# A change to a kernel

A Trainium2 kernel in raw Bass. Each change is traced through the code before it is run; then its result is given, and at the end why.

## The inputs

From the reference program:

~~~python
D_MODEL = 1024
BATCH = 1
SEQ = 256
DEPTH = 1
HEAD_DIM = 64
N_FOX_HEADS = 8
N_DSA_HEADS = 8
N_IDX_HEADS = 4
IDX_DIM = 64
TOPK_MAX = 256
Q_BLOCK = 128
N_BUCKETS = 32
MAX_DISTANCE = 128
D_FF = 4 * D_MODEL
EPS = 1e-6
FOX_W = N_FOX_HEADS * HEAD_DIM
DSA_W = N_DSA_HEADS * HEAD_DIM
SPLIT_SIZES = [
    FOX_W, FOX_W, FOX_W,
    N_FOX_HEADS,
    DSA_W, DSA_W, DSA_W,
    N_IDX_HEADS * IDX_DIM,
    IDX_DIM,
    N_IDX_HEADS,
    D_MODEL, D_MODEL,
]
D_IN = int(sum(SPLIT_SIZES))
SPLIT_POINTS = [int(v) for v in np.cumsum(SPLIT_SIZES)[:-1]]
DEPTH_2 = 2
CHUNK = 64
MEM_LEN = 256
N_A_LAYERS = DEPTH_2 // 2
N_B_LAYERS = DEPTH_2 - N_A_LAYERS
MEM_HEADS = 4
MEM_HEAD_DIM = 64
MEM_W = MEM_HEADS * MEM_HEAD_DIM
MAIN_W = D_MODEL - MEM_W
CONV_W = MAIN_W
CONV_K = 3
DIFF_HEAD_DIM = 64
DIFF_HEADS = MAIN_W // (2 * DIFF_HEAD_DIM)
DIFF_QK = DIFF_HEADS * DIFF_HEAD_DIM
ROPE_DIM = DIFF_HEAD_DIM // 4
ROPE_THETA = 500000.0
D_FF_2 = 4 * D_MODEL
SUBLN_EPS = 1e-5
def setup_inputs(seed=0):
    out = dict(first_inputs(seed))
    for name, value in second_inputs(seed + 1).items():
        if name != "x":
            out[name + "_2"] = value
    return out
def setup_inputs(seed=0):
    import zlib
    import numpy as np
    out = dict(_drawn_inputs(seed))
    spreads = {}
    factors = {'g_norm1': 3.106,
     'b_forget': 4.674,
     'g_norm2': 2.995,
     'norm_mlp_2': 4.221,
     'b_q_norm_2': 8.0,
     'b_lam_2': 3.909,
     'b_subln_2': 8.0,
     'kv_norm_2': 6.675,
     'k_norm_2': 8.0,
     'mem_norm_2': 8.0,
     'mem_q_norm_2': 8.0,
     'mem_k_norm_2': 8.0}
    for name, (base, spread) in spreads.items():
        noise = np.random.default_rng([zlib.crc32(name.encode()), seed]).standard_normal(out[name].shape)
        drawn = base * np.exp(spread * noise) if base else spread * noise
        out[name] = __import__('jax').numpy.asarray(drawn.astype(out[name].dtype))
    for name, factor in factors.items():
        out[name] = (out[name] * factor).astype(out[name].dtype)
    return out
~~~

## The kernel

This version passes the check below. Parts that the changes do not touch are left out, as marked.

~~~python
from contextlib import ExitStack
import numpy as np
import concourse.bass as bass
from concourse import mybir
F32 = mybir.dt.float32
F32R = mybir.dt.float32r
ALU = mybir.AluOpType
ACT = mybir.ActivationFunctionType
AX = mybir.AxisListType
P = 128
T = 256
TT = T // P
D = 1024
KT = D // P
HD = 64
# ... lines 16 to 33 left out
V_C, V_ADA, V_G1, V_G2, V_GF, V_MIX, V_MLP, V_KV, V_MEM = 0, 8, 56, 64, 72, 80, 96, 112, 120
V_CONV, V_SUBLN, V_BQ, V_K, V_MQ, V_MK = 128, 146, 147, 148, 149, 151
VEC_ROWS2 = 25
RING = 4
AHEAD = 3
# ... lines 39 to 44 stand in the diff
        cols = src.rearrange("(k p) n -> p k n", p=P)
        pieces = pieces or [(0, col, 256)]
        units.append(("N", name, [(at, cols[:, :, c:c + width]) for at, c, width in pieces], user))
    def k_unit(name, src, row, col, user=None):
        rows = src[row:row + 512, col:col + 512].rearrange("(k p) n -> p k n", p=P)
        units.append(("K", name, [(0, rows)], user))
    def mlp(name, up, down):
# ... lines 52 to 82 left out
    for c, user in ((MAIN_W, "a"), (2 * MAIN_W, "v"), (0, "v")):
# ... lines 84 to 98 left out
N_MEM, N_IDX, N_FOX, N_GF, N_DSA, N_GD, N_BR, N_OUT, N_MLP0 = 0, 4, 6, 12, 16, 22, 26, 30, 34
N_QM0, N_CONV, N_O0, N_MLP1, N_K, N_Q, N_V, N_O1, N_MLP2 = 66, 67, 76, 80, 112, 115, 119, 122, 126
N_UNITS = 158
# ... lines 102 to 114 left out
class Count:
    def __init__(self):
        self.n, self.turn, self.per = 0, None, 0
    def up(self, k=1):
        self.n += k
        return self.now()
    def now(self, off=0):
        v = self.n + off
        return v if self.turn is None else self.turn * self.per + v
    def enter(self, turn, per):
        self.turn, self.per, self.entered = turn, per, self.n
    def leave(self, turns):
        assert self.n - self.entered == self.per, (self.n - self.entered, self.per)
        self.n = self.entered + self.per * turns
        self.turn = None
def host_tables():
    t = np.arange(P)
    ident = np.eye(P, dtype=np.float32)
    ones = np.ones((P, P), np.float32)
# ... lines 134 to 138 left out
    half = 8
# ... lines 140 to 155 left out
    buckets = np.zeros((33, 384), np.float32)
    buckets[bucket, np.arange(384)] = dist >= 0
    buckets[32] = np.where(dist >= 0, 0, MASKED)
    return {"consts": consts, "chunks": chunks, "rope": rope, "buckets": buckets}
# ... lines 160 to 170 stand in the diff
            emptied[user] += 1
            order.append((user, emptied[user]))
        evac_value.append(emptied[user] if user else None)
    misc_no = {name: i for i, name in enumerate(MISC)}
    power_no = {name: i for i, name in enumerate(POWERS)}
    spread_no = {name: i for i, name in enumerate(SPREAD)}
# ... lines 177 to 183 left out
    with ctx:
        def sb(name, shape, dt=F32):
            return ctx.enter_context(nc.sbuf_tensor(name, shape, dt))
        def sem(name):
            return ctx.enter_context(nc.semaphore(name))
        w_raw = sb("w_raw", [P, RING, 2048])
        w_hi = sb("w_hi", [P, RING, 2048], F32R)
        w_lo = sb("w_lo", [P, RING, 2048], F32R)
        xT = sb("xT", [P, KT, T])
        h_hi = sb("h_hi", [P, KT, T], F32R)
        h_lo = sb("h_lo", [P, KT, T], F32R)
        u_hi = sb("u_hi", [P, KT, T], F32R)
        u_lo = sb("u_lo", [P, KT, T], F32R)
# ... lines 197 to 199 left out
        big = sb("big", [P, 16, T])
        head_bias = sb("head_bias", [P, HEADS, 384])
        idx = sb("idx", [P, 384])
        probs = sb("probs", [P, 2, 512])
        probsT = sb("probsT", [P, 2, 512])
        y_tok = sb("y_tok", [P, TT, 512])
        mem_k = sb("mem_k", [P, 2, 2, T])
        mem_v = sb("mem_v", [P, 2, TT, MEM_W])
        consts = sb("consts", [P, 4 * P])
        vec = sb("vec", [P, 2 * P])
# ... lines 210 to 216 stand in the diff
        rel = sb("rel", [P, 8])
# ... lines 218 to 229 stand in the diff
        lam_in = big[:, 9, :].rearrange("p (a d) -> p a d", a=4)
        diff_v = flat(big, 0, 6).rearrange("p (t n) -> p t n", t=TT)
        diff_q = big[:, 10:16, :]
        chunk_mask = head_bias[:, 4, :]
# ... lines 234 to 236 left out
        S_MEM, S_WI, S_MAX, S_NMAX, S_SUM, S_INV, S_DOT, S_LAM, S_NLAM = 0, 8, 16, 20, 24, 32, 36, 38, 40
        S_DMAX, S_DNMAX, S_DSUM, S_DINV, S_OSS, S_ORSTD = 44, 52, 60, 68, 76, 80
        bank = [ctx.enter_context(nc.psum_tensor(f"bank{i}", [P, 512], F32)) for i in range(8)]
        lin, acc, ps_ada, ps_misc = bank[0:2], bank[2:6], bank[6], bank[7]
# ... lines 241 to 247 stand in the diff
        hi_w, lo_w, unit_done, evac_a, evac_v = (sem(s) for s in ("hi_w", "lo_w", "unit_done", "evac_a", "evac_v"))
        fresh_ready, fresh_hi, fresh_lo = sem("fresh_ready"), sem("fresh_hi"), sem("fresh_lo")
        chain_v, chain_a, chain_g = sem("chain_v"), sem("chain_a"), sem("chain_g")
        misc_full, misc_read = sem("misc_full"), sem("misc_read")
# ... lines 252 to 257 stand in the diff
        qk_normed, rope_cos, rope_done = (sem(s) for s in ("qk_normed", "rope_cos", "rope_done"))
        f_in, f_exp, f_ln, f_ready, sel_ready, f_bc, f_copied, fox_bias = (sem(s) for s in (
            "f_in", "f_exp", "f_ln", "f_ready", "sel_ready", "f_bc", "f_copied", "fox_bias"))
        idx_mm, idx_relu, idx_added, picked, dsa_bias = (sem(s) for s in (
            "idx_mm", "idx_relu", "idx_added", "picked", "dsa_bias"))
        score_mm, score_max, exp_done, turned, turned_copied, y_turned, y_copied = (sem(s) for s in (
            "score_mm", "score_max", "exp_done", "turned", "turned_copied", "y_turned", "y_copied"))
        branch_done, half_done = sem("branch_done"), sem("half_done")
        lam_dots, lam_exp = sem("lam_dots"), sem("lam_exp")
        d_score, d_max, d_exp, mixed, d_turned, d_copied, o_copied, o_sq, o_var, o_rstd, o_scaled = (sem(s) for s in (
            "d_score", "d_max", "d_exp", "mixed", "d_turned", "d_copied", "o_copied", "o_sq", "o_var", "o_rstd", "o_scaled"))
        out_turned, out_copied = sem("out_turned"), sem("out_copied")
        CAUSAL_BLOCKS, CAUSAL_SPAN = [(0, 0, 0), (1, 0, 128), (1, 1, 256)], [(0, 128), (128, 384)]
        FULL_BLOCKS, FULL_SPAN = [(0, 0, 0), (0, 1, 128), (1, 0, 256), (1, 1, 384)], [(0, 256), (256, 512)]
        block = ctx.enter_context(nc.Block())
# ... lines 273 to 291 stand in the diff
                for n in range(n0, n0 + 6):
                    load_unit(n)
                with sp.Fori(0, MLP_LOOPS) as turn:
                    for k in range(BODY):
# ... lines 296 to 298 left out
                        at = sp.snap(turn * 1024 + (512 * step + 256 * (k % 2))) if is_up else sp.snap(turn * 2 + step)
                        free = sp.snap(turn * BODY + (n - RING + 1))
                        sp.wait_ge(lo_w, free)
                        if is_up:
                            sp.dma_start(slot_view(n, 0, 256), up_cols[:, :, bass.ds(at, 256)])\
                                .then_inc(raw_full[n % RING], 16)
                        else:
                            c0 = 512 * (k % 2)
                            sp.dma_start(w_raw[:, n % RING, :].rearrange("p (j k n) -> p j k n", j=1, k=4),
                                         down_rows[:, bass.ds(at, 1), :, c0:c0 + 512]).then_inc(raw_full[n % RING], 16)
                for n in range(n0 + 30, n0 + 32):
                    load_unit(n)
            sp.dma_start(consts[:, :], tables["consts"]).then_inc(consts_in, 16)
            sp.dma_start(mem_tok, vectors["mem"].rearrange("(t p) d -> p t d", p=P)).then_inc(mem_in, 16)
            sp.wait_ge(filled, 1)
            at = 0
            for name, count in (("c", 8), ("b_ada", 48), ("g_norm1", 8), ("g_norm2", 8), ("g_final", 8),
                                ("norm_mix", 16), ("norm_mlp", 16), ("kv_norm", 8), ("mem_norm", 8)):
                sp.dma_start(rows[at:at + count, 0:P], vectors[name].rearrange("(r p) -> r p", p=P)).then_inc(rows_in, 16)
                at += count
            sp.dma_start(rows[0:18, P:2 * P], vectors["a_conv"].rearrange("(r p) -> r p", p=P)).then_inc(rows_in, 16)
            sp.dma_start(rows[18:19, P:2 * P], vectors["b_subln"].rearrange("(r p) -> r p", p=P)).then_inc(rows_in, 16)
            at = 19
            for name, count in (("b_q_norm", 1), ("k_norm", 1), ("mem_q_norm", 2), ("mem_k_norm", 2)):
                for side in range(2):
# ... lines 324 to 357 stand in the diff
            load_mlp(N_MLP1, w["w_up"][0], w["w_down"][0])
            sp.dma_start(flat(big, 6, 9)[:, 0:2 * T + P], tables["rope"]).then_inc(late_in, 16)
            sp.dma_start(big[:, 9, :], vectors["b_lam"].partition_broadcast(P)).then_inc(late_in, 16)
            sp.dma_start(chunk_mask, tables["chunks"]).then_inc(late_in, 16)
            for n in range(N_K, N_MLP2):
                load_unit(n)
            load_mlp(N_MLP2, w["w_up"][1], w["w_down"][1])
            for tt in range(TT):
                sp.wait_ge(out_copied, 2 * tt + 2)
                sp.dma_start(out.rearrange("(t p) d -> p t d", p=P)[:, tt, :], out_tok[:, tt, :]).then_inc(y_out, 16)
            sp.wait_ge(y_out, 32)
        @block.tensor
        def _(pe):
            pairs = Count()
            def mm(dst, lhsT, rhs, start, stop):
                return pe.matmul(dst, lhsT, rhs, start=start, stop=stop, skip_group_check=True)
# ... lines 374 to 376 left out
            def start_unit(n, turn):
                pe.wait_ge(lo_w, n + 1 if turn is None else turn * BODY + (n + 1))
                if before[n]:
                    user, value = before[n]
                    pe.wait_ge(evac_a if user == "a" else evac_v, value if turn is None else turn * 4 + value)
            def product(n, hi, lo, first_tile=0, banks=None, start=True, turn=None, bank_order=False, job=None):
                start_unit(n, turn)
                banks = banks or [lin[lin_bank[n]]]
                kts, nts = (KT, 2) if units[n][0] == "N" else (4, 4)
                wh = w_hi[:, n % RING, :].rearrange("p (k n) -> p k n", k=kts)
                wl = w_lo[:, n % RING, :].rearrange("p (k n) -> p k n", k=kts)
                order = [(kt, nt) for kt in range(kts) for nt in range(nts)]
                if bank_order:
                    order = [(kt, 2 * b + i) for b in range(nts // 2) for kt in range(kts) for i in range(2)]
                for kt, nt in order:
                    if job is not None and kt % 2 == 0 and nt == 0:
                        pe.wait_ge(fresh_lo, job + kt // 2 + 1)
                    for i, (a, b) in enumerate(((wh, hi), (wh, lo), (wl, hi))):
                        last = mm(banks[nt // 2][:, (nt % 2) * T:(nt % 2) * T + T], a[:, kt, nt * P:nt * P + P],
                                  b[:, first_tile + kt, :], start and kt == 0 and nt % 2 == 0 and i == 0, kt == kts - 1 and i == 2)
                    if bank_order and kt == kts - 1 and nt == 1:
                        last.then_inc(half_done, 1)
                last.then_inc(unit_done, 1)
            def product_tok(n, hi, lo):
                start_unit(n, None)
                wh = w_hi[:, n % RING, :].rearrange("p (k n) -> p k n", k=KT)
                wl = w_lo[:, n % RING, :].rearrange("p (k n) -> p k n", k=KT)
                for kt in range(KT):
                    for tt in range(TT):
                        for i, (a, b) in enumerate(((hi, wh), (lo, wh), (hi, wl))):
                            last = mm(lin[lin_bank[n]][:, tt * T:tt * T + T], a[:, kt, tt * P:tt * P + P], b[:, kt, :],
# ... lines 408 to 420 stand in the diff
                    into_misc(f"sum{s}")
                pe.wait_ge(sq_ready, 4 * (s - 1) + q + 1)
                for i in range(2):
                    for tt in range(TT):
                        last = mm(ps_misc[:, tt:tt + 1], probs[:, q % 2, i * T + tt * P:i * T + tt * P + P], ones[:, 0:1],
                                  q == 0 and i == 0 and tt == 0, q == 3 and i == 1)
                last.then_inc(misc_full if q == 3 else sq_used, 1)
# ... lines 428 to 436 left out
            def qk_squares(name, n):
                into_misc("qk." + name)
                pe.wait_ge(evac_a, evac_value[n])
# ... lines 440 to 456 left out
            def rotate(name, src):
                into_misc("rope." + name)
                pe.wait_ge(qk_normed, qk_no["qk." + name] + 1)
                mm(ps_misc[:, :], perm, src, True, True).then_inc(misc_full, 1)
            def to_T(dst_banks, src, sem_done, wait_q=None):
# ... lines 462 to 476 left out
            def attention(name, n_pairs, q_tile, k_tile, values, blocks, span, filler):
                scores(q_tile(0), k_tile(0), span)
                for g in range(n_pairs):
# ... lines 480 to 492 left out
                    for odd in range(2):
                        pe.wait_ge(turned_copied, 2 * G + odd + 1)
                        for tt in range(TT):
                            mine = [(s, c0) for t, s, c0 in blocks if t == tt]
                            for i, (s, c0) in enumerate(mine):
                                at = (2 * odd + tt) * HD
                                last = mm(ps_misc[:, at:at + HD], probsT[:, odd, c0:c0 + P], values(2 * g + odd, s),
# ... lines 500 to 502 left out
            pe.wait_ge(rows_in, 16 * 19)
            pe.transpose(ps_misc[:, 0:P], rows[:, 0:P], ident)
            pe.transpose(ps_misc[:, P:2 * P], rows[:, P:2 * P], ident).then_inc(misc_full, 1)
# ... lines 506 to 538 stand in the diff
                if n == 5:
                    into_misc("wi")
                    pe.wait_ge(evac_a, evac_value[4])
                    for tt in range(TT):
                        last = pe.transpose(ps_misc[:, tt * P:tt * P + P], f_raw[:, tt * P:tt * P + P], ident)
                    last.then_inc(misc_full, 1)
                if n == 6:
                    pe.wait_ge(evac_a, evac_value[5])
# ... lines 547 to 553 left out
                if n == 8:
# ... lines 555 to 557 left out
                    for h in range(HEADS):
                        last = mm(acc[h // 2][:, (h % 2) * T:(h % 2) * T + T], head_bias[:, h, 0:P], f_cum, True, True)
                        if h % 2:
                            last.then_inc(f_bc, 1)
                if n == 9:
# ... lines 563 to 586 stand in the diff
            to_T(acc[0:2], y_tok, y_turned, lambda q: pe.wait_ge(branch_done, q + 1))
            pe.wait_ge(fresh_ready, J_MERGED)
            product(N_BR + 2, u_hi, u_lo, 4, acc[0:2], job=J_DSA)
            pe.wait_ge(branch_done, 4)
            product(N_BR + 3, u_hi, u_lo, 4, acc[2:4])
            for i in range(4):
                product(N_OUT + i, h_hi, h_lo, job=J_MERGED if i == 0 else None)
# ... lines 594 to 596 left out
            def mlp(n0, s, job_h, job_u):
                def up(n, turn=None, job=None):
                    product(n, h_hi, h_lo, turn=turn, job=job)
                    product(n + 1, h_hi, h_lo, turn=turn)
# ... lines 601 to 699 left out
            pe.wait_ge(evac_a, evac_value[N_V + 2])
# ... lines 701 to 730 left out
            for tt in range(TT):
                for q in range(2):
# ... lines 733 to 735 left out
                    if tt == 0 and q == 0:
                        pe.wait_ge(evac_a, emptied["a"])
# ... lines 738 to 742 left out
        def _(act):
            def link(ins):
                ins.then_inc(chain_a, 1)
                act.wait_ge(chain_a, 1)
            def split_w(n, turn=None):
# ... lines 748 to 757 stand in the diff
                if free:
                    act.wait_ge(unit_done, at(free, BODY))
                act.activation(flat(hi, tile, tile + 2), fresh[:, job % 2, :], ACT.Copy).then_inc(fresh_hi, 1)
            def evac(n, dst, func=ACT.Copy, scale=1.0):
                act.wait_ge(unit_done, n + 1)
                act.activation(dst, lin[lin_bank[n]][:, :], func, scale=scale).then_inc(evac_a, 1)
            def evac_qk(name, n, dst):
# ... lines 765 to 769 left out
                act.activation(probs[:, i % 2, :], lin[lin_bank[n]][:, :], ACT.Square).then_inc(evac_a, 1)
            def square_pair(s, q, src):
                if q >= 2:
                    act.wait_ge(sq_used, 3 * (s - 1) + q - 1)
                elif s > 1:
                    act.wait_ge(misc_full, misc_no[f"sum{s - 1}"] + 1)
                act.activation(probs[:, q % 2, :], src, ACT.Square).then_inc(sq_ready, 1)
# ... lines 777 to 792 left out
            def copy_turned(name, g, G, width):
                before_me = misc_no[f"{name}{g}"]
                for odd in range(2):
# ... lines 796 to 799 left out
                    act.activation(probsT[:, odd, 0:width], acc[2 + odd][:, 0:width], ACT.Copy).then_inc(turned_copied, 1)
# ... lines 801 to 830 left out
            act.wait_ge(misc_full, misc_no["vec"] + 1)
            act.activation(ki, lin[lin_bank[4]][:, 0:T], ACT.Copy)
            act.activation(f_raw, lin[lin_bank[4]][:, T:2 * T], ACT.Copy).then_inc(evac_a, 1)
# ... lines 834 to 837 left out
            act.activation(f_low[64:64 + HEADS, :], f_low[64:64 + HEADS, :], ACT.Ln, bias=1.0).then_inc(f_ln, 1)
# ... lines 839 to 850 left out
            for q in range(4):
                act.wait_ge(f_bc, 4)
                act.activation(head_bias[:, 2 * q:2 * q + 2, 128:384], acc[q][:, :].rearrange("p (h s) -> p h s", h=2),
                               ACT.Copy, scale=-1.0).then_inc(f_copied, 1)
            split_w(12)
            evac(9, flat(qk, 6, 8))
            for n in (10, 11):
# ... lines 858 to 860 left out
                act.activation(v_tok[:, :, c0:c0 + 256], lin[lin_bank[n]][:, :].rearrange("p (t c) -> p t c", t=TT),
                               ACT.Copy).then_inc(evac_a, 1)
# ... lines 863 to 876 left out
            for i in range(4, 6):
# ... lines 878 to 881 left out
                act.activation(v_tok[:, :, c0:c0 + 256], lin[lin_bank[n]][:, :].rearrange("p (t c) -> p t c", t=TT),
                               ACT.Copy).then_inc(evac_a, 1)
# ... lines 884 to 903 left out
            def mlp(n0, job_u, ahead=AHEAD):
                def up_step(n, step, turn=None, first=0):
# ... lines 906 to 908 left out
                    for half in range(2):
# ... lines 910 to 912 left out
                        act.wait_ge(unit_done, at(n + half + 1, BODY))
                        act.wait_ge(fresh_lo, at(job + half - 1, 4))
                        act.activation(fresh[:, half, :], lin[half][:, :], ACT.Relu).then_inc(evac_a, 1)
# ... lines 916 to 974 left out
            def evac_v_unit(i):
                act.wait_ge(unit_done, N_V + i + 1)
                act.activation(diff_v[:, :, 256 * i:256 * i + 256],
                               lin[lin_bank[N_V + i]][:, :].rearrange("p (t c) -> p t c", t=TT), ACT.Copy).then_inc(evac_a, 1)
# ... lines 979 to 997 left out
            for h in range(DIFF_HEADS):
# ... lines 999 to 1003 left out
                act.activation(probsT[:, h % 2, 0:384], ps_ada[:, 0:384], ACT.Copy).then_inc(d_copied, 1)
# ... lines 1005 to 1027 left out
        def _(pool):
# ... lines 1029 to 1032 left out
            def power(name):
                pool.wait_ge(misc_read, misc_no[name] + 1)
                at, width = root_at[name], 2 if name.startswith("sum") else 8
                pool.tensor_tensor(root[:, at:at + width], root[:, at:at + width],
                                   minus_half[:, 0:1].to_broadcast([P, width]), ALU.pow).then_inc(root_ready, 1)
            def cos_part(name, src):
                i = rope_no["rope." + name]
                pool.wait_ge(qk_normed, qk_no["qk." + name] + 1)
                if i >= 2:
                    pool.wait_ge(rope_done, i - 1)
# ... lines 1043 to 1048 stand in the diff
            pool.memset(f_cum, 0.0)
            pool.wait_ge(mem_var, 1)
            pool.tensor_tensor(stat[:, S_MEM:S_MEM + 2], stat[:, S_MEM:S_MEM + 2], minus_half[:, 0:1].to_broadcast([P, 2]),
# ... lines 1052 to 1071 stand in the diff
            pool.tensor_tensor(head_bias[:, :, 0:P], toeplitz[:, :, P:2 * P], idx[:, 0:P].unsqueeze(1).to_broadcast([P, HEADS, P]),
# ... lines 1073 to 1078 stand in the diff
                split_h(J_MERGED + q, h_lo, h_hi, 2 * q)
            def norm(s, job=None):
                power(f"sum{s}")
                if job is not None:
                    for q in range(4):
                        split_h(job + q, h_lo, h_hi, 2 * q)
# ... lines 1085 to 1129 left out
        def _(dve):
            chain = Count()
            def link(ins):
                ins.then_inc(chain_v, 1)
                dve.wait_ge(chain_v, chain.up())
            def split_w(n, turn=None):
# ... lines 1136 to 1143 stand in the diff
                from_misc(name)
                width, count = (2, D) if name.startswith("sum") else (8, HD)
                dve.tensor_scalar(root[:, root_at[name]:root_at[name] + width], ps_misc[:, 0:width], 1.0 / count, eps,
                                  ALU.mult, ALU.add).then_inc(misc_read, 1)
# ... lines 1148 to 1172 left out
            def rope_add(name, dst):
# ... lines 1174 to 1180 left out
                dve.tensor_tensor(dst, rope_sin, rope_cosines[:, i % 2, :], ALU.add).then_inc(rope_done, 1)
# ... lines 1182 to 1214 left out
            dve.tensor_copy(vec[:, :], ps_misc[:, 0:2 * P]).then_inc(misc_read, 1)
# ... lines 1216 to 1218 left out
            dve.tensor_scalar(vec[:, V_MQ:V_MQ + 2], vec[:, V_MQ:V_MQ + 2], HD ** -0.5, None, ALU.mult).then_inc(vec_ready, 1)
# ... lines 1220 to 1226 left out
            dve.wait_ge(vec_ready, 1)
            for q in range(4):
                dst = fresh_slot(J_MEM + q)
                dve.wait_ge(mem_turned, q + 1)
                for i in range(2):
                    k = 2 * q + i
# ... lines 1233 to 1245 stand in the diff
                                          op0=ALU.add, op1=ALU.mult))
            dve.wait_ge(spread_full, spread_no["sum1"] + 1)
            normed(J_H1, gs[:, 0, :], acc[0], ada[:, 0:8])
            rstd_read()
# ... lines 1250 to 1255 left out
            dve.wait_ge(evac_a, evac_value[4])
# ... lines 1257 to 1268 left out
            dve.tensor_tensor_scan(f_cum[64:64 + HEADS, :], ones[64:64 + HEADS, 0:1].to_broadcast([HEADS, T]), z, 0.0,
                                   ALU.mult, ALU.add).then_inc(f_ready, 1)
# ... lines 1271 to 1301 left out
            pick_eight()
            from_misc("row")
            dve.tensor_copy(bias_row[0:HEADS, :], ps_misc[0:HEADS, 0:384]).then_inc(misc_read, 1)
            split_w(13)
# ... lines 1306 to 1315 stand in the diff
                gate = flat(big, tile, tile + 2)
                dve.tensor_scalar(gate, gate, 0.5, 0.5, ALU.mult, ALU.add)
            for g in range(4):
                maxima(G_FOX + g, CAUSAL_SPAN, G_FOX)
                split_w(N_GF + g + AHEAD)
# ... lines 1321 to 1337 left out
            for half in range(2):
                split_w(N_BR + half + AHEAD)
                dve.wait_ge(unit_done, N_BR + half + 1)
# ... lines 1341 to 1345 left out
            for half in range(2):
                split_w(N_BR + 2 + half + AHEAD)
                dve.wait_ge(unit_done, N_BR + 2 + half + 1)
                for q in (2 * half, 2 * half + 1):
                    gate = flat(big, 8 + 2 * q, 8 + 2 * q + 2)
# ... lines 1351 to 1356 stand in the diff
                dve.wait_ge(unit_done, n + 1)
                for j in range(2):
                    k = 2 * i + j
                    last = dve.scalar_tensor_tensor(out=xT[:, k, :], in0=lin[lin_bank[n]][:, j * T:j * T + T],
                                                    scalar=ada[:, 16 + k:17 + k], in1=xT[:, k, :], op0=ALU.mult, op1=ALU.add)
# ... lines 1362 to 1370 left out
            def mlp(n0, job_u, gate=None, ahead=AHEAD):
                def up_step(n, step, turn=None):
                    at = lambda value, per: value if turn is None else turn * per + value
                    for half in range(2):
                        split_w(n + half + ahead, turn)
                        dve.wait_ge(evac_a, at(evac_value[n + half], 4))
# ... lines 1377 to 1389 left out
                for q in range(4):
                    if q % 2 == 0:
                        dve.wait_ge(half_done, halves.up())
                    else:
                        dve.wait_ge(unit_done, n0 + 30 + q // 2 + 1)
                    if gate is None:
                        pair = flat(xT, 2 * q, 2 * q + 2)
                        dve.tensor_tensor(pair, acc[q][:, :], pair, ALU.add).then_inc(xt_ready, 1)
# ... lines 1398 to 1424 left out
            def conv(i):
                n = N_CONV + 3 + i
                dve.wait_ge(unit_done, n + 1)
                dve.wait_ge(evac_a, evac_value[N_CONV + i])
                c = flat(big, 2 * i, 2 * i + 2)
                dve.tensor_tensor(c, c, lin[lin_bank[n]][:, :], ALU.mult).then_inc(evac_v, 1)
                dve.wait_ge(evac_v, evac_value[n])
# ... lines 1432 to 1449 left out
            for i in range(3):
# ... lines 1451 to 1454 left out
                dve.tensor_tensor(dst, flat(big, 6 + 2 * i, 8 + 2 * i), lin[lin_bank[n]][:, :], ALU.mult).then_inc(evac_v, 1)
                dve.drain().then_inc(fresh_ready, 1)
            def residual(n0, splits=4):
                for i in range(4):
# ... lines 1459 to 1463 left out
                    dve.tensor_tensor(pair, lin[lin_bank[n]][:, :], pair, ALU.add).then_inc(evac_v, 1)
# ... lines 1465 to 1556 left out
            def o_mean(h):
                dve.wait_ge(o_sq, h + 1)
                at = 2 * (h % 2)
                dve.tensor_scalar(stat[:, S_ORSTD + at:S_ORSTD + at + 2], stat[:, S_OSS + at:S_OSS + at + 2], 1.0 / (2 * HD),
                                  SUBLN_EPS, ALU.mult, ALU.add).then_inc(o_var, 1)
# ... lines 1562 to 1568 left out
            def o_take(h):
# ... lines 1570 to 1572 left out
                dve.tensor_scalar(dst, ps_misc[:, 0:T], vec[:, V_SUBLN:V_SUBLN + 1], None, ALU.mult).then_inc(misc_read, 1)
# ... lines 1574 to 1625 left out
~~~

## The check

Each version is built for the chip and then run in the instruction-level simulator with its race detector on. The run must end, and the outputs must be finite and agree with the reference within bounds. A version can fail by a data race, a semaphore race, a deadlock, NaN or inf, wrong values, a read of memory that it has not written, or a refusal by the build. The simulator fills memory that was never written with NaN and refuses most reads of bytes that still belong to an earlier tile.

## Change 1, to the kernel above

~~~diff
--- before.py
+++ after.py
@@ -39,6 +39,19 @@
 FF_STEPS = FF // 512
 MLP_LOOPS = 3
 BODY = 8
+ADA_UNITS = 24
+ADA_FIRST = 8
+ADA_VECTOR = (0, 2, 4, 6)
+def plan_loads():
+    order = [("w", 0), ("a", 0), ("w", 1), ("a", 1), ("a", 2), ("w", 2), ("a", 3), ("a", 4), ("w", 3), ("a", 5), ("a", 6),
+             ("a", 7), ("w", 4)]
+    a = ADA_FIRST
+    for n in range(5, N_UNITS):
+        order.append(("w", n))
+        if a < ADA_UNITS and n % 5 != 4:
+            order.append(("a", a))
+            a += 1
+    return order
 def plan_units(w):
     units = []
     def n_unit(name, src, col, user, pieces=None):
@@ -160,11 +173,15 @@
 def two_blocks(nc, x, w, vectors, tables, out):
     units = plan_units(w)
     assert len(units) == N_UNITS
-    raw_value, lin_bank, before, evac_value = [], [], [], []
-    slot_count, emptied, order = [0] * RING, {"a": 0, "v": 0}, []
-    for n, (_, _, pieces, user) in enumerate(units):
-        slot_count[n % RING] += 16 * len(pieces)
-        raw_value.append(slot_count[n % RING])
+    loads = plan_loads()
+    slot_of, value_of, slot_count = {}, {}, [0] * RING
+    for i, (kind, n) in enumerate(loads):
+        slot_count[i % RING] += 16 * (len(units[n][2]) if kind == "w" else 1)
+        slot_of[kind, n], value_of[kind, n] = i % RING, slot_count[i % RING]
+    assert all(slot_of["w", n] == n % RING for n in range(N_MLP0, N_UNITS))
+    lin_bank, before, evac_value = [], [], []
+    emptied, order = {"a": 0, "v": 0}, []
+    for n, (_, _, _, user) in enumerate(units):
         lin_bank.append(len(order) % 2 if user else None)
         before.append(order[-2] if user and len(order) >= 2 else None)
         if user:
@@ -210,7 +227,7 @@
         ada = sb("ada", [P, 48])
         gs = sb("gs", [P, 2, KT])
         root = sb("root", [P, root_columns])
-        f_low = sb("f_low", [P, T])
+        ada_late = sb("ada_late", [P, 2, T])
         stat = sb("stat", [P, 96])
         top8 = sb("top8", [P, 2, 8])
         minus_half = sb("minus_half", [P, 1])
@@ -218,12 +235,12 @@
         def flat(t, a, b):
             return t[:, a:b, :].rearrange("p a n -> p (a n)")
         ident, ones, heads2, causal = (consts[:, i * P:i * P + P] for i in range(4))
-        ada_ring = [big[:, 8 * s:8 * s + 8, :] for s in range(2)]
+        ada_part = [big[:, a, :] for a in range(ADA_FIRST)] + [ada_late[:, a % 2, :] for a in range(ADA_FIRST, ADA_UNITS)]
         mem_tok = flat(qk, 0, 8).rearrange("p (t n) -> p t n", t=TT)
         x_tok = flat(head_bias, 0, HEADS)[:, 0:TT * D].rearrange("p (t n) -> p t n", t=TT)
         out_tok = x_tok
         qi, ki = v_tok[:, 0, :].rearrange("p (a n) -> p a n", a=2), v_tok[:, 1, 0:T]
-        f_cum, rows, f_raw = y_tok[:, 0, 0:T], y_tok[:, 0, T:2 * T], y_tok[:, 1, 0:T]
+        f_cum, rows, f_raw, f_low = y_tok[:, 0, 0:T], y_tok[:, 0, T:2 * T], y_tok[:, 1, 0:T], y_tok[:, 1, T:2 * T]
         buckets, bias_row = probsT[:, 0, 0:384], probsT[:, 1, 0:384]
         toeplitz = big[:, 8:16, :]
         cosT, sinT, perm = big[:, 6, :], big[:, 7, :], big[:, 8, 0:P]
@@ -241,7 +258,6 @@
         SKEW = 384 + 1
         bias_dram = nc.dram_tensor("bias_rows", (HEADS, P * SKEW), F32, kind="Internal").ap()
         raw_full = [sem(f"raw_full{s}") for s in range(RING)]
-        ada_full = [sem(f"ada_full{s}") for s in range(2)]
         consts_in, rows_in, mem_in, x_in, small_in = (sem(s) for s in (
             "consts_in", "rows_in", "mem_in", "x_in", "small_in"))
         bias_out, bias_in, late_in, y_out = (sem(s) for s in ("bias_out", "bias_in", "late_in", "y_out"))
@@ -252,6 +268,7 @@
         filled, vec_ready = sem("filled"), sem("vec_ready")
         mem_sq, mem_var, mem_rstd, mem_scaled, mem_turned = (sem(s) for s in (
             "mem_sq", "mem_var", "mem_rstd", "mem_scaled", "mem_turned"))
+        ada_mul_v, ada_mul_g = sem("ada_mul_v"), sem("ada_mul_g")
         ada_done, ada_ready, x_turned = sem("ada_done"), sem("ada_ready"), sem("x_turned")
         xt_ready, sq_ready, sq_used, root_ready, spread_full, spread_read = (sem(s) for s in (
             "xt_ready", "sq_ready", "sq_used", "root_ready", "spread_full", "spread_read"))
@@ -273,19 +290,34 @@
         @block.sync
         def _(sp):
             def slot_view(n, at, width):
+                slot = w_raw[:, slot_of["w", n], :]
                 if units[n][0] == "N":
-                    return w_raw[:, n % RING, :].rearrange("p (k n) -> p k n", k=KT)[:, :, at:at + width]
-                return w_raw[:, n % RING, :].rearrange("p (k n) -> p k n", k=4)
+                    return slot.rearrange("p (k n) -> p k n", k=KT)[:, :, at:at + width]
+                return slot.rearrange("p (k n) -> p k n", k=4)
+            position = {what: i for i, what in enumerate(loads)}
+            def slot_free(kind, n):
+                i = position[kind, n] - RING
+                if i < 0:
+                    return
+                kind, m = loads[i]
+                if kind == "w":
+                    sp.wait_ge(lo_w, m + 1)
+                elif m in ADA_VECTOR:
+                    sp.wait_ge(ada_mul_v, ADA_VECTOR.index(m) + 1)
+                else:
+                    sp.wait_ge(ada_mul_g, m + 1 - sum(v < m for v in ADA_VECTOR))
             def load_unit(n):
-                if n >= RING:
-                    sp.wait_ge(lo_w, n - RING + 1)
+                slot_free("w", n)
                 for at, src in units[n][2]:
-                    sp.dma_start(slot_view(n, at, src.shape[-1]), src).then_inc(raw_full[n % RING], 16)
+                    sp.dma_start(slot_view(n, at, src.shape[-1]), src).then_inc(raw_full[slot_of["w", n]], 16)
             def load_ada(a):
-                if a >= 2:
-                    sp.wait_ge(ada_done, a - 1)
+                slot_free("a", a)
+                s = slot_of["a", a]
                 cols = w["w_ada"].rearrange("(k p) n -> p k n", p=P)[:, :, 256 * a:256 * a + 256]
-                sp.dma_start(ada_ring[a % 2], cols).then_inc(ada_full[a % 2], 16)
+                sp.dma_start(w_raw[:, s, :].rearrange("p (k n) -> p k n", k=KT), cols).then_inc(raw_full[s], 16)
+            def load(first, last):
+                for kind, n in loads[position[first]:position[last] + 1]:
+                    (load_unit if kind == "w" else load_ada)(n)
             def load_mlp(n0, up, down):
                 up_cols = up.rearrange("(k p) n -> p k n", p=P)
                 down_rows = down.rearrange("(j k p) n -> p j k n", j=FF_STEPS, p=P)
@@ -324,34 +356,21 @@
                     sp.dma_start(rows[at:at + count, P + HD * side:P + HD * side + HD],
                                  vectors[name].rearrange("(r p) -> r p", p=HD)).then_inc(rows_in, 16)
                 at += count
-            load_ada(0)
-            load_ada(1)
-            load_unit(0)
+            load(("w", 0), ("w", 1))
             sp.dma_start(x_tok, x.rearrange("(t p) d -> p t d", p=P)).then_inc(x_in, 16)
-            load_unit(1)
+            load(("a", 1), ("w", 2))
             sp.dma_start(rel[0:32, :], vectors["rel_bias"].rearrange("(b h) -> b h", h=HEADS)).then_inc(small_in, 16)
             sp.dma_start(rel[64:64 + HEADS, 0:1], vectors["b_forget"].rearrange("(h o) -> h o", o=1)).then_inc(small_in, 16)
             sp.dma_start(buckets[0:33, :], tables["buckets"]).then_inc(small_in, 16)
-            for a in (2, 4, 6):
-                load_ada(a)
-                load_ada(a + 1)
-                if a < 6:
-                    load_unit(1 + a // 2)
-            for n in range(4, 8):
-                load_unit(n)
-            for k in range(8):
-                load_ada(8 + 2 * k)
-                load_ada(9 + 2 * k)
-                load_unit(8 + k)
+            load(("a", 3), ("w", 15))
             sp.wait_ge(misc_read, misc_no["row"] + 1)
             sp.dma_start(bass.AP(bias_dram.tensor, bias_dram.offset, [[P * SKEW, HEADS], [SKEW, P], [1, 384]]),
                          bias_row[0:HEADS, :].unsqueeze(1).to_broadcast([HEADS, P, 384])).then_inc(bias_out, 16)
             sp.wait_ge(bias_out, 16)
-            sp.wait_ge(ada_done, 24)
+            sp.wait_ge(ada_ready, 1)
             sp.dma_start(toeplitz, bass.AP(bias_dram.tensor, bias_dram.offset + P - 1, [[SKEW - 1, P], [P * SKEW, HEADS], [1, T]]))\
                 .then_inc(bias_in, 16)
-            for n in range(16, N_MLP0):
-                load_unit(n)
+            load(loads[position["w", 15] + 1], ("w", N_MLP0 - 1))
             load_mlp(N_MLP0, w["w_mlp1"], w["w_mlp2"])
             for n in range(N_QM0, N_MLP1):
                 load_unit(n)
@@ -408,13 +427,14 @@
                                       kt == 0 and tt == 0 and i == 0, kt == KT - 1 and i == 2)
                 last.then_inc(unit_done, 1)
             def ada_unit(a):
-                pe.wait_ge(ada_full[a % 2], 16 * (a // 2 + 1))
-                if a == 8:
+                if a in ADA_VECTOR:
+                    pe.wait_ge(ada_mul_v, ADA_VECTOR.index(a) + 1)
+                else:
+                    pe.wait_ge(ada_mul_g, a + 1 - sum(v < a for v in ADA_VECTOR))
+                if a == ADA_FIRST:
                     pe.wait_ge(ada_ready, 1)
                 for nt in range(2):
-                    for kt in range(KT):
-                        last = mm(ps_ada[:, 2 * a + nt:2 * a + nt + 1], ada_ring[a % 2][:, kt, nt * P:nt * P + P],
-                                  vec[:, V_C + kt:V_C + kt + 1], kt == 0, kt == KT - 1)
+                    last = mm(ps_ada[:, 2 * a + nt:2 * a + nt + 1], ada_part[a][:, nt * P:nt * P + P], ones[:, 0:1], True, True)
                 last.then_inc(ada_done, 1)
             def add_squares(s, q):
                 if q == 0:
@@ -506,33 +526,29 @@
             pe.wait_ge(mem_scaled, 2)
             to_T(acc, mem_tok, mem_turned)
             pe.wait_ge(vec_ready, 1)
-            ada_unit(0)
-            ada_unit(1)
             product(0, u_hi, u_lo, job=J_MEM)
-            ada_unit(2)
-            ada_unit(3)
             product_tok(1, u_hi, u_lo)
             qk_squares("mem0", 0)
             pe.wait_ge(x_in, 16)
             to_T(acc, x_tok, x_turned, lambda q: pe.wait_ge(fresh_ready, q + 1))
-            for a in (4, 5):
+            product(2, u_hi, u_lo)
+            for q in range(4):
+                add_squares(1, q)
+            for a in range(3):
                 ada_unit(a)
-                add_squares(1, 2 * a - 8)
-                add_squares(1, 2 * a - 7)
-            product(2, u_hi, u_lo)
-            ada_unit(6)
-            ada_unit(7)
+            product_tok(3, u_hi, u_lo)
             spread_sum(1, acc[0])
-            product_tok(3, u_hi, u_lo)
+            for a in range(3, ADA_FIRST):
+                ada_unit(a)
             qk_squares("mem1", 2)
-            for k in range(8):
-                n = N_IDX + k
-                ada_unit(8 + 2 * k)
-                ada_unit(9 + 2 * k)
+            ada_at = {loads[i - 1][1] - 1: a for i, (kind, a) in enumerate(loads) if kind == "a" and a >= ADA_FIRST}
+            for n in range(N_IDX, N_GF):
                 if n < 10:
                     product(n, h_hi, h_lo, job=J_H1 if n == N_IDX else None)
                 else:
                     product_tok(n, h_hi, h_lo)
+                if n in ada_at:
+                    ada_unit(ada_at[n])
                 if n == 4:
                     spread_qk("mem0", acc[1])
                     spread_qk("mem1", acc[2])
@@ -563,24 +579,25 @@
                     into_misc("row")
                     pe.wait_ge(small_in, 48)
                     mm(ps_misc[0:HEADS, 0:384], rel[0:33, :], buckets[0:33, :], True, True).then_inc(misc_full, 1)
+            def with_ada(n, multiply):
+                multiply(n, h_hi, h_lo)
+                if n in ada_at:
+                    ada_unit(ada_at[n])
             pe.wait_ge(f_copied, 4)
             pe.wait_ge(evac_a, evac_value[11])
             attention("fox", 4, lambda g: qk[:, g, :], lambda g: qk[:, 4 + g, :],
                       lambda h, s: v_tok[:, s, h * HD:h * HD + HD], CAUSAL_BLOCKS, CAUSAL_SPAN,
-                      lambda g: product(N_GF + g, h_hi, h_lo))
-            product(N_DSA, h_hi, h_lo)
+                      lambda g: with_ada(N_GF + g, product))
+            with_ada(N_DSA, product)
             pe.wait_ge(misc_read, misc_no["fox3"] + 1)
             to_T(acc[0:2], y_tok, y_turned)
             for n in range(N_DSA + 1, N_GD):
-                if n < N_DSA + 4:
-                    product(n, h_hi, h_lo)
-                else:
-                    product_tok(n, h_hi, h_lo)
+                with_ada(n, product if n < N_DSA + 4 else product_tok)
             pe.wait_ge(fresh_ready, J_DSA)
             pe.wait_ge(evac_a, evac_value[N_GD - 1])
             attention("dsa", 4, lambda g: qk[:, g, :], lambda g: qk[:, 4 + g, :],
                       lambda h, s: v_tok[:, s, h * HD:h * HD + HD], CAUSAL_BLOCKS, CAUSAL_SPAN,
-                      lambda g: product(N_GD + g, h_hi, h_lo))
+                      lambda g: with_ada(N_GD + g, product))
             product(N_BR, u_hi, u_lo, 0, acc[0:2], job=J_FOX)
             product(N_BR + 1, u_hi, u_lo, 0, acc[2:4])
             pe.wait_ge(misc_read, misc_no["dsa3"] + 1)
@@ -748,10 +765,11 @@
                 if n >= N_UNITS:
                     return
                 at = lambda value, per: value if turn is None else turn * per + value
-                act.wait_ge(raw_full[n % RING], at(raw_value[n], 32))
+                slot = slot_of["w", n]
+                act.wait_ge(raw_full[slot], at(value_of["w", n], 32))
                 if n >= RING:
                     act.wait_ge(unit_done, at(n - RING + 1, BODY))
-                act.activation(w_hi[:, n % RING, :], w_raw[:, n % RING, :], ACT.Copy).then_inc(hi_w, 1)
+                act.activation(w_hi[:, n % RING, :], w_raw[:, slot, :], ACT.Copy).then_inc(hi_w, 1)
             def split_h(job, hi, tile, turn=None, free=None):
                 at = lambda value, per: value if turn is None else turn * per + value
                 act.wait_ge(fresh_ready, at(job + 1, 4))
@@ -1043,6 +1061,19 @@
                 for a in range(2):
                     last = pool.tensor_tensor(rope_cosines[:, i % 2, a * T:a * T + T], src[:, a * T:a * T + T], cosT, ALU.mult)
                 last.then_inc(rope_cos, 1)
+            chain = Count()
+            def link(ins):
+                ins.then_inc(chain_g, 1)
+                pool.wait_ge(chain_g, chain.up())
+            def ada_unit(a):
+                tiles = w_raw[:, slot_of["a", a], :].rearrange("p (k n) -> p k n", k=KT)
+                pool.wait_ge(raw_full[slot_of["a", a]], value_of["a", a])
+                link(pool.tensor_tensor(tiles, tiles, vec[:, V_C:V_C + KT].unsqueeze(2).to_broadcast([P, KT, T]), ALU.mult))
+                for half in (4, 2):
+                    link(pool.tensor_tensor(tiles[:, 0:half, :], tiles[:, 0:half, :], tiles[:, half:2 * half, :], ALU.add))
+                if a >= ADA_FIRST + 2:
+                    pool.wait_ge(ada_done, a - 1)
+                pool.tensor_tensor(ada_part[a], tiles[:, 0, :], tiles[:, 1, :], ALU.add).then_inc(ada_mul_g, 1)
             pool.memset(minus_half[:, :], -0.5)
             pool.memset(rel[:, :], 1.0)
             pool.memset(rows, 0.0).then_inc(filled, 1)
@@ -1052,20 +1083,30 @@
                                ALU.pow).then_inc(mem_rstd, 1)
             for q in range(4):
                 split_h(J_MEM + q, u_lo, u_hi, 2 * q)
+            pool.wait_ge(vec_ready, 1)
+            ada_unit(1)
+            ada_unit(3)
             power("qk.mem0")
+            ada_unit(5)
             pool.wait_ge(x_turned, 4)
             pool.tensor_copy(head_bias[:, :, 0:P], ident[:, 64:64 + HEADS].unsqueeze(2).to_broadcast([P, HEADS, P]))\
                 .then_inc(sel_ready, 1)
             power("sum1")
+            ada_unit(7)
             for q in range(4):
                 split_h(J_H1 + q, h_lo, h_hi, 2 * q)
             power("qk.mem1")
+            for a in range(ADA_FIRST, 14):
+                ada_unit(a)
             pool.wait_ge(f_copied, 4)
             mask = causal.unsqueeze(1).to_broadcast([P, HEADS, P])
             pool.tensor_tensor(head_bias[:, :, 0:P], head_bias[:, :, P:2 * P], mask, ALU.add)
             pool.tensor_tensor(head_bias[:, :, 2 * P:3 * P], head_bias[:, :, 2 * P:3 * P], mask, ALU.add).then_inc(fox_bias, 1)
+            for a in range(14, 19):
+                ada_unit(a)
             for q in range(2):
                 split_h(J_FOX + q, u_lo, u_hi, 2 * q)
+            ada_unit(19)
             pool.wait_ge(bias_in, 16)
             pool.wait_ge(picked, 1)
             pool.wait_ge(score_max, HEADS)
@@ -1073,6 +1114,8 @@
                                ALU.add)
             pool.tensor_tensor(head_bias[:, :, P:3 * P], toeplitz, idx[:, P:3 * P].unsqueeze(1).to_broadcast([P, HEADS, 2 * P]),
                                ALU.add).then_inc(dsa_bias, 1)
+            for a in range(20, ADA_UNITS):
+                ada_unit(a)
             for q in range(2):
                 split_h(J_DSA + q, u_lo, u_hi, 4 + 2 * q)
             for q in range(4):
@@ -1136,8 +1179,19 @@
                 if n >= N_UNITS:
                     return
                 dve.wait_ge(hi_w, n + 1 if turn is None else turn * BODY + (n + 1))
-                dve.tensor_tensor(w_lo[:, n % RING, :], w_raw[:, n % RING, :], w_hi[:, n % RING, :].bitcast(F32),
+                dve.tensor_tensor(w_lo[:, n % RING, :], w_raw[:, slot_of["w", n], :], w_hi[:, n % RING, :].bitcast(F32),
                                   ALU.subtract).then_inc(lo_w, 1)
+            def ada_unit(a):
+                tiles = w_raw[:, slot_of["a", a], :].rearrange("p (k n) -> p k n", k=KT)
+                dve.wait_ge(raw_full[slot_of["a", a]], value_of["a", a])
+                part = ada_part[a]
+                link(dve.tensor_scalar(part, tiles[:, 0, :], vec[:, V_C:V_C + 1], None, ALU.mult))
+                for k in range(1, KT):
+                    last = dve.scalar_tensor_tensor(out=part, in0=tiles[:, k, :], scalar=vec[:, V_C + k:V_C + k + 1], in1=part,
+                                                    op0=ALU.mult, op1=ALU.add)
+                    if k < KT - 1:
+                        link(last)
+                last.then_inc(ada_mul_v, 1)
             def from_misc(name):
                 dve.wait_ge(misc_full, misc_no[name] + 1)
             def mean_square(name, eps=EPS):
@@ -1233,13 +1287,16 @@
                     last = dve.tensor_scalar(dst[:, i * T:i * T + T], acc[q][:, i * T:i * T + T], vec[:, V_MEM + k:V_MEM + k + 1],
                                              None, ALU.mult)
                 last.then_inc(fresh_ready, 1)
-            for n in range(AHEAD + 1):
+            for n in range(3):
                 split_w(n)
+                ada_unit(ADA_VECTOR[n])
             mean_square("qk.mem0")
+            split_w(3)
+            ada_unit(ADA_VECTOR[3])
             mean_square("sum1")
             split_w(4)
             split_w(5)
-            dve.wait_ge(ada_done, 8)
+            dve.wait_ge(ada_done, ADA_FIRST)
             dve.tensor_tensor(ada[:, 0:16], ps_ada[:, 0:16], vec[:, V_ADA:V_ADA + 16], ALU.add).then_inc(ada_ready, 1)
             dve.wait_ge(ada_ready, 1)
             link(dve.scalar_tensor_tensor(out=gs[:, 0, :], in0=ada[:, 8:16], scalar=1.0, in1=vec[:, V_G1:V_G1 + 8],
@@ -1306,10 +1363,6 @@
             pick_eight()
             split_w(14)
             pick_eight()
-            dve.wait_ge(ada_done, 24)
-            link(dve.tensor_tensor(ada[:, 16:48], ps_ada[:, 16:48], vec[:, V_ADA + 16:V_ADA + 48], ALU.add))
-            dve.scalar_tensor_tensor(out=gs[:, 1, :], in0=ada[:, 32:40], scalar=1.0, in1=vec[:, V_G2:V_G2 + 8],
-                                     op0=ALU.add, op1=ALU.mult)
             dve.wait_ge(fox_bias, 1)
             def sigmoid(n, tile):
                 dve.wait_ge(evac_a, evac_value[n])
@@ -1351,6 +1404,10 @@
                     link(dve.tensor_tensor(gate, gate, acc[q][:, :], ALU.mult))
                     dve.tensor_tensor(fresh_slot(J_MERGED + q), gate, flat(big, 2 * q, 2 * q + 2), ALU.add)\
                         .then_inc(fresh_ready, 1)
+            dve.wait_ge(ada_done, ADA_UNITS)
+            link(dve.tensor_tensor(ada[:, 16:48], ps_ada[:, 16:48], vec[:, V_ADA + 16:V_ADA + 48], ALU.add))
+            dve.scalar_tensor_tensor(out=gs[:, 1, :], in0=ada[:, 32:40], scalar=1.0, in1=vec[:, V_G2:V_G2 + 8],
+                                     op0=ALU.add, op1=ALU.mult)
             for i in range(4):
                 n = N_OUT + i
                 split_w(n + AHEAD)
~~~

### Trace

1. Hunks in order.
- `plan_loads` defines one load order for weights (w) and ada units (a).
- `slot_of`/`value_of` replace `raw_value`.
- `ada_late` [P,2,T] replaces the `f_low` tensor, and `f_low` becomes `y_tok[:, 1, T:2T]`.
- `ada_part` (big 0..7, then `ada_late`) replaces `ada_ring`.
- `ada_full` goes; `ada_mul_v` and `ada_mul_g` come.
- SP gets `slot_free` and the merged loads; toeplitz now waits `ada_ready` rather than `ada_done` 24.
- PE `ada_unit` becomes one matmul by `ones` per column, and its calls move.
- ACT and DVE `split_w` read `slot_of`.
- Pool and DVE gain `ada_unit`. The last ada read moves from before fox to before N_OUT.

2. Load positions: w0 0, a0 1, w1 2, a1 3, a2 4, w2 5, a3 6, a4 7, w3 8, a5 9, a6 10, a7 11, w4 12, w5 13, a8 14, w6 15, a9 16. Middle: w10 22, a12 23, w14 30, w15 31, a16 32. Last: w23 46, a23 47, w24 48. From there w n sits at n+24, so its slot is n % 4. The assertion for n >= 34 holds. In the MLP loop SP still writes `n % RING`, and 8 units over 4 slots add 32 per slot and turn, matching `at(value_of["w", n], 32)`.

3. Can a slot be overwritten early? `slot_free` waits on the tenant four positions back. For a weight, `lo_w` m+1 covers the ACT read too, since DVE first waits `hi_w`. Pool order is 1,3,5,7,8..23, and `m + 1 - sum(v < m)` gives 1,2,3,4,5..20. DVE order 0,2,4,6 gives 1..4. Pool's last add carries `ada_mul_g` and its earlier operations are linked; DVE's last `scalar_tensor_tensor` carries `ada_mul_v`, likewise. Only one tenant's DMAs are in flight per `raw_full`, so the trap of two DMAs sharing a semaphore does not arise.

4. Arithmetic. Pool multiplies 8 tiles by c and folds 8 to 4 to 2 to 1. DVE accumulates k=0..7. The matmul with `ada_part[a][:, nt*P:...]` as lhsT and a ones column sums over partitions, giving column 2a+nt. The value is the old one up to rounding. All operands are F32 in SBUF and start at partition 0, so the hazard of two quadrants does not apply. `vec` is read after `vec_ready`.

5. PSUM. Each matmul has start=True and writes a single column; per the Trainium skill's PSUM page, first_mm clears bits and not data, so older columns survive. DVE reads `ps_ada[:, 0:16]` after `ada_done` 8, while PE unit 8 waits `ada_ready`. The other columns now stay in bank 6 through both attentions. Printed users there are `lin`, `acc` and `ps_misc`; printed `ps_ada` use in attention is in the later diff attention. Lines of `scores` are left out.

6. `ada_late` reuse: unit 10 waits `ada_done` 9, meaning unit 8 was consumed. Unit 23 waits 22, meaning unit 21. The two-buffer parity is right. big 0..7 is finished at `ada_done` 8, before products from n=4 on. big 8..15 is no longer used by ada, so toeplitz may load without `ada_done` 24.

7. `f_low` bytes: `f_cum`, `rows` and `f_raw` hold the other three quarters of `y_tok`. The fox results overwrite it after the forget scan. Its initial writes before `Ln` are in omitted lines, under the same name and shape.

8. Space, in KiB: three w rings 96, xT 8, h/u 32, big 16, head_bias 12, idx 1.5, probs and probsT 8, y_tok 4, mem_k and mem_v 8, consts 2, vec 1. `qk`, `v_tok` and `fresh`, from their views, are 8+4+4. That is 209408 bytes. ada 192, gs 64, ada_late 2048, stat 384, top8 64, minus_half 4, rel 32 bring 212196. The limit is about 208 KiB, or about 212,800, leaving about 600 bytes for `root`, whose width is not printed. It would need about 150 columns to overflow; a few 8-wide and 2-wide fields stay below.

9. Does startup deadlock? w2 needs a0 on DVE, after the J_MEM writes. a4's load needs Pool a1, after `split_h` J_MEM. w3 needs DVE a2. If ACT took w3 before J_MEM, it would cycle. In the old code w3's load waited `ada_done` 4, after `product(0, job=J_MEM)`, so ACT must already split J_MEM first. For w2 the old wait was only `ada_done` 2, and ACT's opening lines are omitted; that place stays open. w4 and w6 depend on nothing later in ACT than their old loads did.

10. PE startup: `product(2)` now precedes `add_squares`, needing `lo_w` 3. DVE splits w2 before either `mean_square`. It is safe if ACT splits w2 before squares 2 and 3, again unseen. Pool `power("sum1")` needs DVE's `mean_square("sum1")`, after ada 6, whose load needs Pool a3, already done. Unit 7 then closes `ada_done` 8.

11. Middle. `ada_at`: 4:8, 5:9, 6:10, 7:11, 9:12, 10:13, 11:14, 12:15, 14:16, 15:17, 16:18, 17:19, 19:20, 20:21, 21:22, 22:23. Unit 14 waits on Pool after `f_copied`, which follows the PE's `f_bc` at n=8. w15 needs `ada_mul_g` 11 (unit 14), and DVE asks for w15 only after `fox_bias`. w16 needs 12; unit 15 needs `ada_done` 14, from n=10. w18 needs 13, with unit 16 after `ada_done` 15, from n=11. w20 needs 15, with unit 18 after `ada_done` 17, from n=14. No cycle.

12. Late. PE unit 19 at n=17 waits Pool behind J_FOX splits, whose `y_turned` was issued before n=17. w21 needs `ada_mul_g` 16, so ACT must split J_FOX before w21; that order is omitted. Unit 20 at n=19 sits behind `dsa_bias`, needing toeplitz, `picked` and `score_max` 8, none waiting on n=20. Units 21..23 wait `ada_done` 20, 21, 22, from n=17, 19, 20. Their loads need `lo_w` 20 and `ada_mul_g` 17 and 18. All 24 finish at n=22, before DVE's moved wait.

13. `chain_g` was an existing semaphore. Pool's new `link` counts it from 1; any other use lies in omitted lines. `ada[:, 16:48]` is linked before gs and the N_OUT reads.

14. No printed line fails. The riskiest new accesses are the shared `w_raw` slots, closed by `slot_free` and the linked increments. The remaining risk is a cycle through ACT's unseen order, then space. The forecast is a pass, with deadlock the main alternative.

Verdict before the run: it passes the check (chance of passing: 69 in 100).

### Result

The version passed the check.

## Why change 1 passed

A near version deadlocked:

~~~text
DeadlockException: Deadlock detected!
simulate(): machine quiescent with 46 timeline(s) still parked — deadlock:
  core 0 I-1395: parked on SemWait { wait: SyncWait { sync_type: semaphore, id: 162, ant_name: Some("exp_done"), wait_mode: sem_ge_imm, wait_value: Some(1), wait_reg: None }, receive_overhead_ns: 29 }
  core 0 I-152: parked on SemWait { wait: SyncWait { sync_type: semaphore, id: 114, ant_name: Some("lo_w"), wait_mode: sem_ge_imm, wait_value: Some(16), wait_reg: None }, receive_overhead_ns: 0 }
[cut]
~~~

From that version to this one:

~~~diff
--- before.py
+++ after.py
@@ -1364,8 +1364,4 @@
             split_w(14)
             pick_eight()
-            dve.wait_ge(ada_done, 24)
-            link(dve.tensor_tensor(ada[:, 16:48], ps_ada[:, 16:48], vec[:, V_ADA + 16:V_ADA + 48], ALU.add))
-            dve.scalar_tensor_tensor(out=gs[:, 1, :], in0=ada[:, 32:40], scalar=1.0, in1=vec[:, V_G2:V_G2 + 8],
-                                     op0=ALU.add, op1=ALU.mult)
             dve.wait_ge(fox_bias, 1)
             def sigmoid(n, tile):
@@ -1409,4 +1405,8 @@
                     dve.tensor_tensor(fresh_slot(J_MERGED + q), gate, flat(big, 2 * q, 2 * q + 2), ALU.add)\
                         .then_inc(fresh_ready, 1)
+            dve.wait_ge(ada_done, ADA_UNITS)
+            link(dve.tensor_tensor(ada[:, 16:48], ps_ada[:, 16:48], vec[:, V_ADA + 16:V_ADA + 48], ALU.add))
+            dve.scalar_tensor_tensor(out=gs[:, 1, :], in0=ada[:, 32:40], scalar=1.0, in1=vec[:, V_G2:V_G2 + 8],
+                                     op0=ALU.add, op1=ALU.mult)
             for i in range(4):
                 n = N_OUT + i
~~~

The moved read of `ps_ada` was the easiest place to break. The last product from the change, `ada_unit(23)`, is now issued on PE at n=22, inside the dsa attention, so `dve.wait_ge(ada_done, ADA_UNITS)` must come after all DVE work that PE needs to get there. It stands after the merged gates and before the `N_OUT` loop, where `ada[:, 16 + k:17 + k]` is first read.

The near version kept `dve.wait_ge(ada_done, 24)` before the fox loop. There DVE holds back `maxima(G_FOX + g, ...)` and `split_w(N_GF + g + AHEAD)`, whose first call is w15. The message fits, though it does not name engines. `exp_done` >= 1 is likely PE, waiting for exponentials that follow the DVE maxima. `lo_w` >= 16 is likely SP: w17 has load position 35, the slot's last tenant is w15 at 31, and `slot_free` asks for `lo_w` 16. DVE waits for PE's n=22 and PE waits for DVE.

In the passing kernel before the change that wait was safe there, because PE issued units 0 to 7 during startup and the other 16 in its `for k in range(8)` loop, all before fox. The rule comes from the code: each engine's waits block what follows them in its stream.

On a chip. No chip run of this version is shown, and a pass in the simulator leaves that open.

The trace in hindsight. The forecast was right. Step 12 decided it: "All 24 finish at n=22, before DVE's moved wait"; it did not work out the cycle that the old place would have made.

Step 11, "w18 needs 13": w18 is at 37, its slot's former tenant w16 at 33, so it needs `lo_w` 17; `ada_mul_g` 13 gates a18 at 36. Step 9, "depend on nothing later in ACT than their old loads did": w6 now needs a7, which Pool computes after `power("sum1")`, hence all four squares; the old load, behind `ada_done` 6, needed only the first two.

Steps 5, 7, 8, 9, 10, 12 and 13 leaned on left-out lines; step 8 guessed the `root` width. The pass settles their doubts about ACT's order and space in the simulator and build.

To carry over. When producers are spread later through one engine's stream, find the last one's new place and check that no consumer engine waits for the full count before issuing work that the producer needs to reach it.
